# Expert loop: evacuation of the down-projection bank into `y_s` moved from ScalarE to VectorE, with its waits and the scratch of the final squares

A Trainium2 kernel in raw Bass, reviewed for correctness before it was run.

## The reference

~~~python
import jax, jax.numpy as jnp
from jax import lax
import numpy as np
D_MODEL = 1024
BATCH = 1
SEQ = 256
DEPTH = 1
N_HEADS_ATTN = 8
HEAD_DIM = 64
ROPE_DIM = HEAD_DIM // 4
ROPE_THETA = 500000.0
N_HEADS_IDX = 8
IDX_DIM = 64
TOPK_MAX = 256
Q_BLOCK = 128
N_POOL_GROUPS = 4
POOL_GROUP_DIM = 64
POOL_WINDOWS = (2, 4, 8, 16)
N_MEM = 256
N_HEADS_MEM = 4
N_BRANCHES = 3
N_EXPERTS = 32
TOP_K = 4
D_EXPERT = D_MODEL
SWIGLU_ALPHA = 1.702
SWIGLU_LIMIT = 7.0
MOE_BLOCK = 128
EPS = 1e-6
ATTN_W = N_HEADS_ATTN * HEAD_DIM
POOL_W = N_POOL_GROUPS * POOL_GROUP_DIM
MEM_W = N_HEADS_MEM * HEAD_DIM
IDXQ_W = N_HEADS_IDX * IDX_DIM
IN_SPLITS = (ATTN_W, ATTN_W, ATTN_W, IDXQ_W, IDX_DIM, N_HEADS_IDX, POOL_W, MEM_W)
IN_W = sum(IN_SPLITS)
kernel_name = "hybrid_dsa_pool_memory_moe_block"
def rmsnorm(x, g):
    xf = x.astype(jnp.float32)
    y = xf * lax.rsqrt(jnp.mean(xf * xf, axis=-1, keepdims=True) + EPS)
    return (y * g.astype(jnp.float32)).astype(x.dtype)
def partial_rope(x, pos):
    half = ROPE_DIM // 2
    inv = jnp.power(jnp.float32(ROPE_THETA), -jnp.arange(half, dtype=jnp.float32) / half)
    ang = pos.astype(jnp.float32)[:, None] * inv[None, :]
    cos = jnp.cos(ang)[None, :, None, :]
    sin = jnp.sin(ang)[None, :, None, :]
    xr = x[..., :ROPE_DIM].astype(jnp.float32)
    x1, x2 = xr[..., :half], xr[..., half:]
    rot = jnp.concatenate([x1 * cos - x2 * sin, x2 * cos + x1 * sin], axis=-1).astype(x.dtype)
    return jnp.concatenate([rot, x[..., ROPE_DIM:]], axis=-1)
def dsa_attention(q, k, v, iq, ik, iw):
    B, S = q.shape[0], q.shape[1]
    n_top = min(TOPK_MAX, S // 4)
    nb = S // Q_BLOCK
    key_pos = jnp.arange(S, dtype=jnp.int32)
    gather = jax.vmap(lambda a, i: a[i])
    ikf = ik.astype(jnp.float32)
    def to_blocks(a):
        return jnp.moveaxis(a.reshape((B, nb, Q_BLOCK) + a.shape[2:]), 1, 0)
    def block(args):
        qb, iqb, iwb, start = args
        q_pos = start + jnp.arange(Q_BLOCK, dtype=jnp.int32)
        causal = key_pos[None, :] <= q_pos[:, None]
        sc = jnp.einsum('bqhd,bsd->bqhs', iqb.astype(jnp.float32), ikf) * (IDX_DIM ** -0.5)
        sc = jnp.einsum('bqhs,bqh->bqs', jax.nn.relu(sc), iwb.astype(jnp.float32))
        sc = jnp.where(causal[None], sc, -jnp.inf)
        _, sel = lax.top_k(sc, n_top)
        k_sel = gather(k, sel)
        v_sel = gather(v, sel)
        logits = jnp.einsum('bqhd,bqkhd->bhqk', qb, k_sel).astype(jnp.float32) * (HEAD_DIM ** -0.5)
        valid = sel <= q_pos[None, :, None]
        logits = jnp.where(valid[:, None], logits, -jnp.inf)
        p = jax.nn.softmax(logits, axis=-1).astype(v.dtype)
        return jnp.einsum('bhqk,bqkhd->bqhd', p, v_sel)
    starts = jnp.arange(nb, dtype=jnp.int32) * Q_BLOCK
    out = lax.map(block, (to_blocks(q), to_blocks(iq), to_blocks(iw), starts))
    return jnp.moveaxis(out, 0, 1).reshape(B, S, -1)
def multiscale_pool(u, w_group, scale):
    B, S = u.shape[0], u.shape[1]
    ug = u.reshape(B, S, N_POOL_GROUPS, POOL_GROUP_DIM)
    cs = jnp.cumsum(ug.astype(jnp.float32), axis=1)
    cs = jnp.concatenate([jnp.zeros_like(cs[:, :1]), cs], axis=1)
    t = jnp.arange(S, dtype=jnp.int32)[:, None]
    win = jnp.array(POOL_WINDOWS, dtype=jnp.int32)[None, :]
    lo = jnp.maximum(t + 1 - win, 0)
    g_idx = jnp.arange(N_POOL_GROUPS, dtype=jnp.int32)[None, :]
    win_sum = cs[:, 1:] - cs[:, lo, g_idx]
    cnt = (t + 1 - lo).astype(jnp.float32)[None, :, :, None]
    pooled = (win_sum / cnt - ug.astype(jnp.float32)).astype(u.dtype)
    mixed = jnp.einsum('bsgc,gcd->bsgd', pooled, w_group)
    return mixed.reshape(B, S, POOL_W) * scale
def memory_attention(qm, mem_n, w_mem_kv):
    B, S = qm.shape[0], qm.shape[1]
    M = mem_n.shape[1]
    kv = mem_n @ w_mem_kv
    km = kv[..., :MEM_W].reshape(B, M, N_HEADS_MEM, HEAD_DIM)
    vm = kv[..., MEM_W:].reshape(B, M, N_HEADS_MEM, HEAD_DIM)
    q = qm.reshape(B, S, N_HEADS_MEM, HEAD_DIM)
    logits = jnp.einsum('bshd,bmhd->bhsm', q, km).astype(jnp.float32) * (HEAD_DIM ** -0.5)
    p = jax.nn.softmax(logits, axis=-1).astype(vm.dtype)
    return jnp.einsum('bhsm,bmhd->bshd', p, vm).reshape(B, S, MEM_W)
def moe(xn, w_router, b_router, w_up, b_up, w_down, b_down):
    B, S, D = xn.shape
    N = B * S
    A = N * TOP_K
    xt = xn.reshape(N, D)
    logits = (xt @ w_router + b_router).astype(jnp.float32)
    top_val, top_idx = lax.top_k(logits, TOP_K)
    gate = jax.nn.softmax(top_val, axis=-1)
    e_flat = top_idx.reshape(A).astype(jnp.int32)
    tok_flat = jnp.repeat(jnp.arange(N, dtype=jnp.int32), TOP_K)
    g_flat = gate.reshape(A)
    order = jnp.argsort(e_flat)
    e_sorted = e_flat[order]
    counts = jnp.bincount(e_flat, length=N_EXPERTS).astype(jnp.int32)
    padded = ((counts + MOE_BLOCK - 1) // MOE_BLOCK) * MOE_BLOCK
    start = jnp.cumsum(counts) - counts
    pend = jnp.cumsum(padded)
    pstart = pend - padded
    dest = pstart[e_sorted] + (jnp.arange(A, dtype=jnp.int32) - start[e_sorted])
    n_rows = A + N_EXPERTS * MOE_BLOCK
    n_blocks = n_rows // MOE_BLOCK
    row_tok = jnp.full((n_rows,), N, jnp.int32).at[dest].set(tok_flat[order])
    row_gate = jnp.zeros((n_rows,), jnp.float32).at[dest].set(g_flat[order])
    block_e = jnp.minimum(
        jnp.searchsorted(pend, jnp.arange(n_blocks, dtype=jnp.int32) * MOE_BLOCK, side='right'),
        N_EXPERTS - 1).astype(jnp.int32)
    x_pad = jnp.concatenate([xt, jnp.zeros((1, D), xt.dtype)], axis=0)
    def expert_block(args):
        rows, e = args
        hb = x_pad[rows] @ w_up[e] + b_up[e]
        glu = jnp.minimum(hb[:, :D_EXPERT], SWIGLU_LIMIT)
        lin = jnp.clip(hb[:, D_EXPERT:], -SWIGLU_LIMIT, SWIGLU_LIMIT)
        act = glu * jax.nn.sigmoid(SWIGLU_ALPHA * glu) * (lin + 1.0)
        return act @ w_down[e] + b_down[e]
    y_rows = lax.map(expert_block, (row_tok.reshape(n_blocks, MOE_BLOCK), block_e)).reshape(n_rows, D)
    y = jnp.zeros((N + 1, D), jnp.float32).at[row_tok].add(row_gate[:, None] * y_rows.astype(jnp.float32))
    return y[:N].reshape(B, S, D).astype(xn.dtype)
def setup_inputs(seed: int = 0) -> dict:
    key = jax.random.key(seed)
    ks = jax.random.split(key, 24)
    f32 = jnp.float32
    L = DEPTH
    def nrm(k, shape, fan_in):
        return jax.random.normal(k, shape, f32) * (fan_in ** -0.5)
    def gain(k, shape):
        return 1.0 + 0.05 * jax.random.normal(k, shape, f32)
    def bias(k, shape, s=0.02):
        return s * jax.random.normal(k, shape, f32)
    return {
        "x": jax.random.normal(ks[0], (BATCH, SEQ, D_MODEL), f32),
        "mem": jax.random.normal(ks[1], (BATCH, N_MEM, D_MODEL), f32),
        "norm_mix_g": gain(ks[2], (L, D_MODEL)),
        "w_in": nrm(ks[3], (L, D_MODEL, IN_W), D_MODEL),
        "w_gate": nrm(ks[4], (L, D_MODEL, N_BRANCHES * D_MODEL), D_MODEL),
        "b_gate": bias(ks[5], (L, N_BRANCHES * D_MODEL)),
        "w_proj_attn": nrm(ks[6], (L, ATTN_W, D_MODEL), ATTN_W),
        "w_proj_pool": nrm(ks[7], (L, POOL_W, D_MODEL), POOL_W),
        "w_proj_mem": nrm(ks[8], (L, MEM_W, D_MODEL), MEM_W),
        "pool_w_group": nrm(ks[9], (L, N_POOL_GROUPS, POOL_GROUP_DIM, POOL_GROUP_DIM), POOL_GROUP_DIM),
        "pool_scale": gain(ks[10], (L, POOL_W)),
        "mem_norm_g": gain(ks[11], (L, D_MODEL)),
        "w_mem_kv": nrm(ks[12], (L, D_MODEL, 2 * MEM_W), D_MODEL),
        "w_out": nrm(ks[13], (L, D_MODEL, D_MODEL), D_MODEL),
        "norm_ffn_g": gain(ks[14], (L, D_MODEL)),
        "w_router": nrm(ks[15], (L, D_MODEL, N_EXPERTS), D_MODEL),
        "b_router": bias(ks[16], (L, N_EXPERTS), 0.01),
        "w_up": nrm(ks[17], (L, N_EXPERTS, D_MODEL, 2 * D_EXPERT), D_MODEL),
        "b_up": bias(ks[18], (L, N_EXPERTS, 2 * D_EXPERT)),
        "w_down": nrm(ks[19], (L, N_EXPERTS, D_EXPERT, D_MODEL), D_EXPERT),
        "b_down": bias(ks[20], (L, N_EXPERTS, D_MODEL)),
        "norm_final_g": gain(ks[21], (D_MODEL,)),
    }
def reference(x, mem, norm_mix_g, w_in, w_gate, b_gate, w_proj_attn, w_proj_pool, w_proj_mem,
              pool_w_group, pool_scale, mem_norm_g, w_mem_kv, w_out, norm_ffn_g,
              w_router, b_router, w_up, b_up, w_down, b_down, norm_final_g):
    B, S, D = x.shape
    pos = jnp.arange(S, dtype=jnp.int32)
    split_points = tuple(int(p) for p in np.cumsum(IN_SPLITS)[:-1])
    h = x
    for l in range(DEPTH):
        xn = rmsnorm(h, norm_mix_g[l])
        proj = xn @ w_in[l]
        q, k, v, iq, ik, iw, u, qm = jnp.split(proj, split_points, axis=-1)
        q = partial_rope(q.reshape(B, S, N_HEADS_ATTN, HEAD_DIM), pos)
        k = partial_rope(k.reshape(B, S, N_HEADS_ATTN, HEAD_DIM), pos)
        v = v.reshape(B, S, N_HEADS_ATTN, HEAD_DIM)
        iq = partial_rope(iq.reshape(B, S, N_HEADS_IDX, IDX_DIM), pos)
        ik = partial_rope(ik.reshape(B, S, 1, IDX_DIM), pos)[:, :, 0]
        iw = iw * (N_HEADS_IDX ** -0.5)
        y_attn = dsa_attention(q, k, v, iq, ik, iw)
        y_pool = multiscale_pool(u, pool_w_group[l], pool_scale[l])
        y_mem = memory_attention(qm, rmsnorm(mem, mem_norm_g[l]), w_mem_kv[l])
        gates = jax.nn.sigmoid(xn @ w_gate[l] + b_gate[l]).reshape(B, S, N_BRANCHES, D)
        merged = (gates[:, :, 0] * (y_attn @ w_proj_attn[l])
                  + gates[:, :, 1] * (y_pool @ w_proj_pool[l])
                  + gates[:, :, 2] * (y_mem @ w_proj_mem[l]))
        h = h + merged @ w_out[l]
        h = h + moe(rmsnorm(h, norm_ffn_g[l]), w_router[l], b_router[l], w_up[l], b_up[l],
                    w_down[l], b_down[l])
    return rmsnorm(h, norm_final_g)
_drawn_inputs = setup_inputs
def setup_inputs(seed=0):
    import zlib
    import numpy as np
    out = dict(_drawn_inputs(seed))
    spreads = {}
    factors = {'b_gate': 3.714, 'mem_norm_g': 3.436, 'b_up': 5.587, 'b_down': 6.378}
    for name, (base, spread) in spreads.items():
        noise = np.random.default_rng([zlib.crc32(name.encode()), seed]).standard_normal(out[name].shape)
        drawn = base * np.exp(spread * noise) if base else spread * noise
        out[name] = __import__('jax').numpy.asarray(drawn.astype(out[name].dtype))
    for name, factor in factors.items():
        out[name] = (out[name] * factor).astype(out[name].dtype)
    return out
~~~

## The kernel before

This version passed the check below.

Parts that the change does not touch are left out, as marked.

~~~python
from contextlib import ExitStack
import concourse.bass as bass
from concourse import mybir
F32 = mybir.dt.float32
BF16 = mybir.dt.bfloat16
F32R = mybir.dt.float32r
I32 = mybir.dt.int32
ALU = mybir.AluOpType
ACT = mybir.ActivationFunctionType
AX = mybir.AxisListType
P = 128
S = 256
B = S // P
D = 1024
KC = D // P
M = 256
HEADS = 8
IHEADS = 8
MHEADS = 4
MPAIRS = MHEADS // 2
PAIRS = (MHEADS + HEADS) // 2
HD = 64
ROPE = 16
HALF = ROPE // 2
TOPK = S // 4
G = 4
NE = 32
TOP = 4
FE = 1024
EPS = 1e-6
ALPHA = 1.702
LIMIT = 7.0
SLOTS = 64
MAX_ROUNDS = S // SLOTS
BIG = 3.0e38
TAKEN = -3.4e38
UNSEL = -1.0e30
C_Q, C_K, C_V, C_IQ, C_IK, C_IW, C_U, C_QM = 0, 512, 1024, 1536, 2048, 2112, 2120, 2376
IN_W = 2632
A_W = C_QM - C_IK
GB = 2 * KC + 2
N_CONST = 9
RING_SLOTS = 4
RS = 4096
FRONT = ["A", "IQ", "Q", "K", "V", "QM", "KV", "G0", "G1", "G2", "G3", "G4", "G5", "PA", "PPM", "O0", "O1"]
UP_W = 2 * FE
UP_CHUNKS = D // P
DOWN_W = 2 * D
DOWN_SLOTS = FE // P // 2
DOWN0 = UP_CHUNKS * UP_W
RING_W = DOWN0 + DOWN_SLOTS * DOWN_W
PIECE_W = 2 * UP_W
UP_PIECES = UP_CHUNKS // 2
DOWN_PIECES = DOWN_SLOTS // 2
PIECES = UP_PIECES + DOWN_PIECES
WSLOTS = 11
GROUP = 8
ROUND_SKIPS = ((), (2,), (1, 10), (3, 9), (3, 8))
SLOT_OF = [s for skips in ROUND_SKIPS for s in range(WSLOTS) if s not in skips]
USES = [SLOT_OF.count(s) for s in range(WSLOTS)]
USE_OF = [SLOT_OF[:m].count(s) for m, s in enumerate(SLOT_OF)]
PIECE_BEFORE = [max(n for n in range(-GROUP * PIECES, m) if SLOT_OF[n] == s) for m, s in enumerate(SLOT_OF)]
assert UP_W == DOWN_W and len(SLOT_OF) == GROUP * PIECES and NE % GROUP == 0 and SLOT_OF[:WSLOTS] == list(range(WSLOTS))
UNITS = [(name, "rows", j) for name in ("A", "IQ", "Q", "K", "V") for j in range(KC // 2)]
UNITS += [("QM", "cols", c) for c in range(2)]
# ... lines 66 to 68 left out
P_UNIT = UNITS.index(("P", "cols", 0))
O_UNIT = UNITS.index(("O0", "rows", 0))
assert FRONT.index("PPM") == FRONT.index("PA") + 1 and FRONT.index("PA") % RING_SLOTS < RING_SLOTS - 1
XE_BANK, PUT_BANK, ACT_BANK, DOWN_BANK, XET_BANK = 2, 5, 0, 5, 1
SUM_BANKS = (3, 4, 6, 7)
UNIT_SLOTS = 3
UNIT_W = 1024
# ... lines 76 to 106 left out
JOBS = psum_jobs()
FILLED = {name: n + 1 for n, (name, _) in enumerate(JOBS)}
BANK = {name: n % 8 for n, (name, _) in enumerate(JOBS)}
OWNER = dict(JOBS)
EMPTIED = {}
# ... lines 112 to 117 left out
LAST_USE = {"KV": FILLED["vm"]}
LAST_SPLIT = {name: n + 1 for n, (name, _, _) in enumerate(UNITS)}
# ... lines 120 to 133 left out
def hybrid_layer_kernel(nc, x, mem, w_in, w_gate, w_proj_attn, w_proj_pool, w_proj_mem, gains, pool_w_group,
# ... lines 135 to 137 left out
    with ctx:
        def sb(name, shape, dt=F32):
            return ctx.enter_context(nc.sbuf_tensor(name, shape, dt))
        def sem(name):
            return ctx.enter_context(nc.semaphore(name))
# ... lines 143 to 155 left out
        gm_area = sb("gm_area", [P, 3 * KC * S + B * D])
        gate_area = at("gate_area", [P, 3 * KC, S], gm_at)
        merged_parts = at("merged_parts", [P, 2, KC, S], gm_at, F32R)
        mem_at = gm_at + 4 * 3 * KC * S
# ... lines 160 to 208 left out
        def view(area, start, *dims):
# ... lines 210 to 218 left out
            return flat
        iq_s = view(gate_area, 0, B, 512)
        q_s = view(gate_area, 1024, B, 512)
        k_s = view(gate_area, 2048, B, 512)
        iqT = view(gate_area, 3072, 4, S)
        pool_a = view(gate_area, 4096, B, G, S)
        gates = gate_area
        qmT = view(xn_area, 0, 2, S)
        kmT = view(xn_area, 512, 2, M)
# ... lines 228 to 254 left out
        g2_bc = view(yl_area, 4 * S, D)
        glu = view(gate_area, 0, FE // 2)
        lin = view(gate_area, 512, FE // 2)
        sig = view(gate_area, 1024, FE // 2)
        act_s = lin
        xeT = view(gate_area, 2048, KC // 2, P)
        actT = view(gate_area, 2560, KC // 2, P)
        sel_slot = view(gate_area, 3072, B, SLOTS)
        put = view(gate_area, 3200, B, P)
        putT = view(gate_area, 3456, B, P)
        hot = view(gate_area, 3712, SLOTS // 2).bitcast(BF16)
        wslot = [ring[:, n * PIECE_W:(n + 1) * PIECE_W] for n in range(PIECES)]
        wslot += [view(qe_area, 0, PIECE_W), view(gm_area, 4096, PIECE_W), view(xv_area, 0, PIECE_W),
                  view(my_area, 0, PIECE_W), view(pl_area, 2 * S, PIECE_W)]
        y_s = view(pT_s, 0, D // 2)
        xe_s = view(pT_s, 0, D // 2)
        unused = xe_s.bitcast(BF16)
        gf_bc = wslot[SLOT_OF[GROUP * PIECES - PIECES]][:, 0:D]
        fin = mem_s
        psum = ctx.enter_context(nc.psum_tensor("psum", [P, 8, 512], F32))
# ... lines 275 to 328 left out
        up_done = sem("up_done")
        piece_used = sem("piece_used")
        glu_ready = sem("glu_ready")
        sig_ready = sem("sig_ready")
        act_ready = sem("act_ready")
        act_turned = sem("act_turned")
        actT_ready = sem("actT_ready")
        y_ready = sem("y_ready")
        put_done = sem("put_done")
        stored = sem("stored")
# ... lines 339 to 360 left out
        def bank(name):
            return psum[:, BANK[name], :]
        def rounds_of(eng):
            return nc.values_load(rounds_i[0:1, 0:1], engines=[eng.engine], min_val=1, max_val=MAX_ROUNDS)
        @block.sync
        def _(sp):
# ... lines 367 to 437 left out
            def load_group(g, first):
                e0, n_group = g
                for m in range(first, GROUP * PIECES):
                    sp.wait_ge(piece_used, n_group * (GROUP * PIECES) + PIECE_BEFORE[m] + 1)
                    load(e0 + m // PIECES, m % PIECES, SLOT_OF[m])
            load_group((0, 0), WSLOTS)
            with sp.Fori(1, NE // GROUP) as g:
# ... lines 445 to 466 left out
        def _(act):
# ... lines 468 to 474 left out
            def squares_of(src, at, b, unused=None):
                return nc.scalar.activation(view(gate_area, 2048 + 1024 * b, D) if unused is None else unused, src[:, b, :],
                                            ACT.Square, accum_out=st[:, at + b:at + b + 1])
            def root(at):
                nc.scalar.activation(st[:, at + 4:at + 6], st[:, at:at + 2], ACT.Sqrt, bias=eps_s[:, 0:1],
                                     scale=1.0 / D).then_inc(squares, 1)
            def split(u):
# ... lines 482 to 489 left out
                src, hi, _ = unit_views(u)
                nc.scalar.activation(hi, src, ACT.Copy).then_inc(hi_ready, 1)
            act.wait_ge(got_eps, 1)
            nc.scalar.activation(warm[:], eps_s[:], ACT.Sqrt)
# ... lines 494 to 502 left out
            for j in range(4):
                t = empty(("xT", j))
                for c in range(2):
                    k = 2 * j + c
                    ins = nc.scalar.activation(xT_hi[:, k, :], t[:, c * S:(c + 1) * S], ACT.Copy, scale=gT[:, k:k + 1])
                ins.then_inc(xT_hi_ready, 1)
                if j == 1:
# ... lines 510 to 519 left out
            def copy(name, dst, part=None):
                t = empty(name)
                src_ap = t if part is None else part(t)
                nc.scalar.activation(dst, src_ap, ACT.Copy).then_inc(act_emptied, 1)
            def pair(t):
                return t.rearrange("p (c s) -> p c s", c=2)
# ... lines 526 to 592 left out
            def copy_pT(n):
                t = empty(("pT", n))
                if n >= 2:
                    act.wait_ge(bank_filled, FILLED["o", n // 2 - 1])
                if n < MHEADS:
                    nc.scalar.activation(pT_s[:, n % 2, :], t, ACT.Copy).then_inc(act_emptied, 1)
                else:
                    nc.scalar.activation(pT_s[:, n % 2, 0:S + P], t[:, 0:S + P], ACT.Copy).then_inc(act_emptied, 1)
            act.wait_ge(dve_emptied, EMPTIED["mix"])
            exps(0)
            exps(1)
            for m in range(PAIRS):
                gate(4 * m)
                gate(4 * m + 1)
                copy_pT(2 * m)
                copy_pT(2 * m + 1)
                if m + 1 < MPAIRS:
                    exps(2 * m + 2)
                    exps(2 * m + 3)
                gate(4 * m + 2)
                if MPAIRS <= m + 1 < PAIRS:
                    exps(2 * m + 2)
                    exps(2 * m + 3)
                gate(4 * m + 3)
            act.wait_ge(bank_filled, FILLED["o", PAIRS - 1])
            act.dma_start(g2_bc, norm_ffn_g.to_broadcast([P, D])).then_inc(got_late, 16)
            for f in range(KC):
                split(P_UNIT + UNIT_SLOTS + f)
                act.wait_ge(merged_ready, f + 1)
                nc.scalar.activation(merged_hi[:, f, :], bank(("br", f, 0))[:, 0:S], ACT.Copy)\
                  .then_inc(merged_hi_ready, 1)
            for u in range(O_UNIT + UNIT_SLOTS, len(UNITS)):
                split(u)
            def copy_x2T(b, hf):
                t = empty(("x2T", b, hf))
                nc.scalar.activation(x2T[:, 4 * hf:4 * hf + 4, b * P:(b + 1) * P],
                                     t.rearrange("p (k s) -> p k s", k=4), ACT.Copy).then_inc(act_emptied, 1)
            copy_x2T(0, 0)
            copy_x2T(1, 0)
            nc.scalar.activation(warm[:], eps_s[:], ACT.Sqrt)
            act.wait_ge(dve_emptied, EMPTIED["out", 0, 1])
            link(squares_of(h_s, 16, 0, unused))
            copy_x2T(0, 1)
            act.wait_ge(dve_emptied, EMPTIED["out", 1, 1])
            link(squares_of(h_s, 16, 1, unused))
            root(16)
            copy_x2T(1, 1)
            act.wait_ge(route_max, 1)
            for b in range(B):
                ins = nc.scalar.activation(gex[:, b, :], rt[:, b, TOP:], ACT.Exp, bias=rsm[:, b:b + 1])
            ins.then_inc(route_exp, 1)
            def copy_gathered(i):
                act.wait_ge(gathered, i + 1)
                nc.scalar.activation(xe_s, psum[:, XE_BANK, :], ACT.Copy).then_inc(xe_copied, 1)
            def copy_xeT(i):
                act.wait_ge(xe_turned, i + 1)
                nc.scalar.activation(xeT, psum[:, XET_BANK, :].rearrange("p (q c) -> p q c", c=P), ACT.Copy)\
                  .then_inc(xe_ready, 1)
            copy_gathered(0)
            copy_xeT(0)
            act.wait_ge(route_done, 1)
            rounds = rounds_of(act)
            with act.Fori(0, rounds) as r:
                with act.Fori(0, NE // GROUP) as g:
                    for u in range(GROUP):
                        e = g * GROUP + u
                        i = r * NE + e
                        act.wait_ge(glu_ready, i + 1)
                        nc.scalar.activation(sig, glu, ACT.Sigmoid, scale=ALPHA).then_inc(sig_ready, 1)
                        copy_gathered(i + 1)
                        act.wait_ge(put_turned, i + 1)
                        nc.scalar.activation(putT, psum[:, PUT_BANK, 0:B * P].rearrange("p (b c) -> p b c", b=B),
                                             ACT.Copy).then_inc(putT_ready, 1)
                        act.wait_ge(act_turned, i + 1)
                        nc.scalar.activation(actT, psum[:, ACT_BANK, :].rearrange("p (q c) -> p q c", c=P), ACT.Copy)\
                          .then_inc(actT_ready, 1)
                        copy_xeT(i + 1)
                        act.wait_ge(piece_used, PIECES * (i + 1))
                        nc.scalar.activation(y_s, psum[:, DOWN_BANK, :], ACT.Copy).then_inc(y_ready, 1)
            nc.scalar.activation(warm[:], eps_s[:], ACT.Sqrt)
            for b in range(B):
                act.wait_ge(put_done, 2 * (b + 1))
                both = psum[:, SUM_BANKS[2 * b]:SUM_BANKS[2 * b] + 2, :].rearrange("p a n -> p (a n)")
                nc.scalar.activation(view(gate_area, 2048 + 1024 * b, D), both, ACT.Square,
                                     accum_out=st[:, 24 + b:25 + b]).then_inc(last_squares, 1)
                act.wait_ge(last_squares, b + 1)
                nc.scalar.activation(st[:, 28 + b:29 + b], st[:, 24 + b:25 + b], ACT.Sqrt, bias=eps_s[:, 0:1],
                                     scale=1.0 / D).then_inc(squares, 1)
        @block.vector
        def _(dve):
            own = [0]
            def link(ins):
                own[0] += 1
                ins.then_inc(dve_own, 1)
                dve.wait_ge(dve_own, own[0])
            nc.vector.memset(eps_s[:], EPS).then_inc(got_eps, 1)
            def inverse_rms(at, count):
                dve.wait_ge(squares, count)
                nc.vector.reciprocal(st[:, at + 6:at + 8], st[:, at + 4:at + 6]).then_inc(inverse, 1)
                dve.wait_ge(inverse, count)
            def scale_rows(dst, src, at, count):
                inverse_rms(at, count)
                for b in range(B):
                    nc.vector.tensor_scalar(dst[:, b, :], src[:, b, :], st[:, at + 6 + b:at + 7 + b], None, ALU.mult)\
                      .then_inc(scaled, 1)
            def empty(name):
                dve.wait_ge(bank_filled, FILLED[name])
                return bank(name)
            t = empty("gains")
            nc.vector.tensor_copy(gT[:, 0:gains.shape[0]], t[:, 0:gains.shape[0]]).then_inc(dve_emptied, 1)
            scale_rows(xn_area, h_s, 0, 1)
            for j in range(4):
                t = empty(("xT", j))
                dve.wait_ge(xT_hi_ready, j + 1)
                for c in range(2):
                    k = 2 * j + c
                    ins = nc.vector.scalar_tensor_tensor(out=xT_lo[:, k, :], in0=t[:, c * S:(c + 1) * S],
                                                         scalar=gT[:, k:k + 1], in1=xT_hi[:, k, :].bitcast(F32),
                                                         op0=ALU.mult, op1=ALU.subtract)
                ins.then_inc(dve_emptied, 1)
            scale_rows(mem_s, mem_s, 8, 2)
            for b in range(B):
                t = empty(("A", b))
                o = C_U - C_IK
                nc.vector.tensor_copy(u_s[:, b, :], t[:, o:o + G * HD])
                nc.vector.tensor_copy(ik_s[:, b, 0:HD], t[:, 0:HD])
                nc.vector.tensor_copy(ik_s[:, b, HD:2 * HD], t[:, 0:HD])
                o = C_IW - C_IK
                nc.vector.tensor_scalar(iw_s[:, b, :], t[:, o:o + IHEADS], IHEADS ** -0.5, None, ALU.mult)\
                  .then_inc(dve_emptied, 1)
                dve.wait_ge(dve_emptied, EMPTIED["A", b])
            rotated = [0]
            def rotate(t, b, heads):
                v = t[:, b, :].rearrange("p (h d) -> p h d", h=heads)
                cc = rope[:, b:b + 1, 0:ROPE].to_broadcast([P, heads, ROPE])
                s1 = rope[:, b:b + 1, ROPE:ROPE + HALF].to_broadcast([P, heads, HALF])
                s2 = rope[:, b:b + 1, ROPE + HALF:2 * ROPE].to_broadcast([P, heads, HALF])
                c, s = rope_t[:, 0, 0:heads, :], rope_t[:, 1, 0:heads, :]
                nc.vector.tensor_tensor(c, v[:, :, 0:ROPE], cc, ALU.mult)
                nc.vector.tensor_tensor(s[:, :, 0:HALF], v[:, :, HALF:ROPE], s1, ALU.mult)
                link(nc.vector.tensor_tensor(s[:, :, HALF:ROPE], v[:, :, 0:HALF], s2, ALU.mult))
                nc.vector.tensor_tensor(v[:, :, 0:ROPE], c, s, ALU.add).then_inc(roped, 1)
                rotated[0] += 1
                dve.wait_ge(roped, rotated[0])
            dve.wait_ge(got_rope, 16)
            for b in range(B):
                rotate(ik_s, b, 2)
            for b in range(B):
                dve.wait_ge(act_emptied, EMPTIED["IQ", b])
                rotate(iq_s, b, HEADS)
            for j in range(4):
                t = empty(("memT", j))
                for c in range(2):
                    k = 2 * j + c
                    ins = nc.vector.tensor_scalar(memT[:, k, :], t[:, c * M:(c + 1) * M], gT[:, KC + k:KC + k + 1],
                                                  None, ALU.mult)
                ins.then_inc(dve_emptied, 1)
            for b in range(B):
                dve.wait_ge(act_emptied, EMPTIED["Q", b])
# ... lines 752 to 868 left out
            take_merged_lo(KC - 1)
            dve.wait_ge(got_late, 16)
            for hf in range(2):
                for b in range(B):
                    t = empty(("out", b, hf))
                    cols = slice(hf * 512, hf * 512 + 512)
                    nc.vector.scalar_tensor_tensor(out=h_s[:, b, cols], in0=t, scalar=0.5, in1=h_s[:, b, cols],
                                                   op0=ALU.mult, op1=ALU.add).then_inc(dve_emptied, 1)
                    dve.wait_ge(dve_emptied, EMPTIED["out", b, hf])
                    nc.vector.tensor_tensor(xn2[:, b, cols], h_s[:, b, cols], g2_bc[:, cols], ALU.mult)\
                      .then_inc(scaled, 1)
            nc.vector.memset(rt[:, :, 0:TOP], BIG)
            inverse_rms(16, 3)
            t = empty("logits")
            for b in range(B):
                ins = nc.vector.scalar_tensor_tensor(out=rt[:, b, TOP:], in0=t[:, b * NE:(b + 1) * NE],
                                                     scalar=st[:, 22 + b:23 + b], in1=br_s[:, b, :], op0=ALU.mult,
                                                     op1=ALU.add)
            ins.then_inc(dve_emptied, 1)
            dve.wait_ge(dve_emptied, EMPTIED["logits"])
            for b in range(B):
                ins = nc.vector.max(out=rt8[:, b, :], in_=rt[:, b, :])
            link(ins)
            nc.vector.tensor_scalar(rsm[:, 0:B], rt8[:, :, TOP:TOP + 1].rearrange("p b o -> p (b o)"), -1.0, None, ALU.mult)\
              .then_inc(route_max, 1)
            for b in range(B):
                ins = nc.vector.match_replace(out=rt_m[:, b, :], in_to_replace=rt8[:, b, :], in_values=rt[:, b, :],
                                              imm_value=TAKEN)
            link(ins)
            nc.vector.tensor_scalar(sel[:], rt_m[:, :, TOP:], (TAKEN - BIG) / 2, None, ALU.is_lt).then_inc(selected, 1)
            dve.wait_ge(selected, 1)
            dve.wait_ge(route_exp, 1)
            for b in range(B):
                ins = nc.vector.scalar_tensor_tensor(out=gex[:, b, :], in0=gex[:, b, :], scalar=1.0, in1=sel[:, b, :],
                                                     op0=ALU.mult, op1=ALU.mult, accum_out=rsm[:, 2 + b:3 + b])
            link(ins)
            link(nc.vector.reciprocal(rsm[:, 4:6], rsm[:, 2:4]))
            for b in range(B):
                ins = nc.vector.tensor_scalar(gts[:, b, :], gex[:, b, :], rsm[:, 4 + b:5 + b], None, ALU.mult)
            ins.then_inc(weighted, 1)
            def gather_columns(e, n):
                if n is not None:
                    dve.wait_ge(gathered, n)
                for b in range(B):
                    ins = nc.vector.tensor_scalar(sel_slot[:, b, :], iota[:, 0:SLOTS], posm[:, b, bass.ds(e, 1)],
                                                  st[:, 22 + b:23 + b], ALU.is_equal, ALU.mult)
                ins.then_inc(slots_ready, 1)
            t = empty("pos")
            pos = t[:, 0:B * NE].rearrange("p (b e) -> p b e", b=B)
            nc.vector.scalar_tensor_tensor(out=posm[:, :, 0:NE], in0=pos, scalar=1.0, in1=sel[:], op0=ALU.add,
                                           op1=ALU.mult).then_inc(dve_emptied, 1)
            dve.wait_ge(dve_emptied, EMPTIED["pos"])
            link(nc.vector.tensor_scalar(posm[:, :, 0:NE], posm[:, :, 0:NE], -1.0, None, ALU.add))
            gather_columns(0, None)
            nc.vector.tensor_scalar(rt8[:, 0, 0:MAX_ROUNDS], iota[:, 0:MAX_ROUNDS], float(SLOTS), None, ALU.mult)
            t = empty("total")
            nc.vector.reduce_max(rsm[:, 6:7], t[:, 0:NE], AX.X).then_inc(dve_emptied, 1)
            dve.wait_ge(dve_emptied, EMPTIED["total"])
            nc.vector.tensor_scalar(posm[:, :, NE:NE + 1], posm[:, :, 0:1], -float(SLOTS), None, ALU.add)
            link(nc.vector.tensor_scalar(rt8[:, 1, 0:MAX_ROUNDS], rt8[:, 0, 0:MAX_ROUNDS], rsm[:, 6:7], None,
                                         ALU.is_lt))
            link(nc.vector.reduce_sum(rsm[:, 7:8], rt8[:, 1, 0:MAX_ROUNDS], AX.X))
            nc.vector.tensor_copy(rounds_i[:, :], rsm[0:1, 7:8]).then_inc(route_done, 1)
            nc.vector.memset(putT, 0.0).then_inc(putT_ready, 1)
            dve.wait_ge(xe_turned, 1)
            nc.vector.memset(y_s, 0.0).then_inc(y_ready, 1)
            dve.wait_ge(route_done, 1)
            rounds = rounds_of(dve)
            link_base = own[0]
            with dve.Fori(0, rounds) as r:
                with dve.Fori(0, NE // GROUP) as g:
                    for u in range(GROUP):
                        e = g * GROUP + u
                        i = r * NE + e
                        gather_columns(e + 1, i + 1)
                        dve.wait_ge(y_ready, i + 1)
                        for b in range(B):
                            nc.vector.tensor_scalar(put[:, b, :], iota[:], posm[:, b, bass.ds(e, 1)],
                                                    gts[:, b, bass.ds(e, 1)], ALU.is_equal, ALU.mult)
                        nc.vector.tensor_copy(hot[0:96, :], expert_b[:, bass.ds(e, 1)].to_broadcast([96, SLOTS]))\
                          .then_inc(put_ready, 1)
                        dve.wait_ge(glu_done, i + 1)
                        nc.vector.tensor_scalar(glu, psum[:, 0, :], LIMIT, None, ALU.min).then_inc(glu_ready, 1)
                        dve.wait_ge(up_done, i + 1)
                        nc.vector.tensor_scalar(lin, psum[:, 1, :], LIMIT, -LIMIT, ALU.min, ALU.max).then_inc(lin_ready, 1)
                        dve.wait_ge(lin_ready, 2 * i + 1)
                        nc.vector.scalar_tensor_tensor(out=lin, in0=lin, scalar=1.0, in1=glu, op0=ALU.add, op1=ALU.mult)\
                          .then_inc(lin_ready, 1)
                        dve.wait_ge(sig_ready, i + 1)
                        dve.wait_ge(lin_ready, 2 * i + 2)
                        nc.vector.tensor_tensor(act_s, lin, sig, ALU.mult).then_inc(act_ready, 1)
                nc.vector.tensor_scalar(posm[:], posm[:], -float(SLOTS), None, ALU.add).then_inc(dve_own, 1)
                dve.wait_ge(dve_own, link_base + r + 1)
            for b in range(B):
                dve.wait_ge(squares, 4 + b)
                nc.vector.reciprocal(st[:, 30 + b:31 + b], st[:, 28 + b:29 + b]).then_inc(inverse, 1)
                dve.wait_ge(inverse, 4 + b)
                dve.wait_ge(put_done, 2 * (b + 1))
                dve.wait_ge(got_late, 32)
                for hf in range(2):
                    cols = slice(hf * 512, hf * 512 + 512)
                    nc.vector.scalar_tensor_tensor(out=fin[:, b, cols], in0=psum[:, SUM_BANKS[2 * b + hf], :],
                                                   scalar=st[:, 30 + b:31 + b], in1=gf_bc[:, cols], op0=ALU.mult,
                                                   op1=ALU.mult).then_inc(g_final, 1)
        @block.tensor
        def _(pe):
            def fill(name):
                n = FILLED[name] - 1
                if n >= 8:
                    prev, who = JOBS[n - 8]
                    pe.wait_ge(emptied[who], EMPTIED[prev])
                return bank(name)
            def done(ins):
                ins.then_inc(bank_filled, 1)
            def keep_busy(t, count):
                for _ in range(count):
                    nc.tensor.matmul(t[:, 3 * P:4 * P], ones[:], ones[:], start=True, stop=True)
            pe.wait_ge(ones_set, 1)
            keep_busy(psum[:, 7, :], 11)
            pe.wait_ge(got_ident, 16)
            pe.wait_ge(got_gains, 16)
            t = fill("gains")
            n = gains.shape[0]
            done(nc.tensor.transpose(t[:, 0:n], graw[0:n, :], ident[0:n, 0:n]))
            def transposes(kind, src, count_sem, count):
                for j in range(4):
                    t = fill((kind, j))
                    for c in range(2):
                        k = 2 * j + c
                        for b in range(B):
                            if j == 0 and c == 0 and count_sem is not None:
                                pe.wait_ge(count_sem, count + b)
                            ins = nc.tensor.transpose(t[:, c * S + b * P:c * S + (b + 1) * P],
                                                      src[:, b, k * P:(k + 1) * P], ident[:])
                    done(ins)
            keep_busy(psum[:, 7, :], 9)
            transposes("xT", xn_area, scaled, 1)
            n_unit = [0]
            def next_unit():
                u = n_unit[0]
                n_unit[0] += 1
                pe.wait_ge(lo_ready, u + 1)
                return unit_views(u)[1:]
            def three_passes(t, lhs, rhs, first, last):
                for n, (a, b) in enumerate(((0, 0), (0, 1), (1, 0))):
                    ins = nc.tensor.matmul(t, lhs[a], rhs[b], start=(first and n == 0), stop=(last and n == 2))
                return ins
            def project(name, cols):
                t = [fill((name, b)) for b in range(B)]
                for j in range(KC // 2):
                    if name == "A":
                        pe.wait_ge(dve_emptied, EMPTIED["xT", j])
                    hi, lo = next_unit()
                    for i in range(2):
                        k = 2 * j + i
                        for b in range(B):
                            s = slice(b * P, (b + 1) * P)
                            ins = three_passes(t[b][:, 0:cols], (xT_hi[:, k, s], xT_lo[:, k, s]),
                                               (hi[:, i, :], lo[:, i, :]), k == 0, k == KC - 1)
                            if k == KC - 1:
                                done(ins)
                    if j < KC // 2 - 1:
                        ins.then_inc(unit_used, 1)
            project("A", A_W)
            project("IQ", 512)
            transposes("memT", mem_s, scaled, 3)
            project("Q", 512)
# ... lines 1036 to 1227 left out
            def begin_sum(b):
                for hf in range(2):
                    bank_free(SUM_BANKS[2 * b + hf])
                    pe.wait_ge(dve_emptied, EMPTIED["out", b, hf])
                    nc.tensor.matmul(psum[:, SUM_BANKS[2 * b + hf], :], ident[:], h_s[:, b, hf * 512:hf * 512 + 512],
                                     start=True, stop=False)
            begin_sum(0)
# ... lines 1235 to 1242 left out
            def gather(n):
                pe.wait_ge(slots_ready, n + 1)
                for b in range(B):
                    for hf in range(2):
                        ins = nc.tensor.matmul(psum[hf * SLOTS:(hf + 1) * SLOTS, XE_BANK, :], sel_slot[:, b, :],
                                               xn2[:, b, hf * 512:hf * 512 + 512], start=(b == 0), stop=(b == B - 1))
                ins.then_inc(gathered, 1)
            def turn_gathered(n):
                pe.wait_ge(xe_copied, n + 1)
                for q in range(KC // 2):
                    ins = nc.tensor.transpose(psum[:, XET_BANK, q * P:(q + 1) * P], xe_s[:, q * P:(q + 1) * P], ident[:])
                ins.then_inc(xe_turned, 1)
            def put_back(n, last=False):
                pe.wait_ge(y_ready, n + 1)
                pe.wait_ge(putT_ready, n + 1)
                for j in range(4):
                    b, hf = j // 2, j % 2
                    part = slice(hf * SLOTS, (hf + 1) * SLOTS)
                    ins = nc.tensor.matmul(psum[:, SUM_BANKS[j], :], putT[part, b, :], y_s[part, :], start=False, stop=last)
                    if last:
                        ins.then_inc(put_done, 1)
            bank_free(XE_BANK)
            gather(0)
            bank_free(XET_BANK)
            keep_busy(psum[:, XET_BANK, :], 3)
            turn_gathered(0)
            pe.wait_ge(dve_emptied, EMPTIED["total"])
# ... lines 1270 to 1275 left out
            def piece(u, n, n_group):
                m = u * PIECES + n
                s = SLOT_OF[m]
                pe.wait_ge(got_piece[s], 16 * (n_group * USES[s] + USE_OF[m] + 1))
                return wslot[s]
            with pe.Fori(0, rounds) as r:
                with pe.Fori(0, NE // GROUP) as g:
                    n_group = r * (NE // GROUP) + g
                    for u in range(GROUP):
# ... lines 1285 to 1288 left out
                        for k in range(UP_CHUNKS):
# ... lines 1290 to 1292 left out
                            for c in range(2):
                                for lo, col in tiles:
                                    at = col + FE * c
                                    lhsT = xeT[:, k % 4, (k // 4) * SLOTS:(k // 4 + 1) * SLOTS]
                                    ins = nc.tensor.matmul(psum[lo:lo + SLOTS, c, :], lhsT, w[:, at:at + 512],
                                                           start=(k == 0), stop=False)
                                if k == UP_CHUNKS - 1:
                                    if c == 1:
                                        ins.then_inc(piece_used, 1)
                                    else:
                                        pe.wait_ge(put_ready, i + 1)
                                    for lo, col in tiles:
                                        at = col + FE * c
                                        bias_ins = nc.tensor.matmul(psum[lo:lo + SLOTS, c, :], hot[0:96, :],
                                                                    b_part[0:96, at:at + 512], start=False, stop=True)
                                    bias_ins.then_inc(up_done if c == 1 else glu_done, 1)
                            if k % 2 == 1 and k < UP_CHUNKS - 1:
                                ins.then_inc(piece_used, 1)
                        gather(i + 1)
                        for b in range(B):
                            ins = nc.tensor.transpose(psum[:, PUT_BANK, b * P:(b + 1) * P], put[:, b, :], ident[:])
                        ins.then_inc(put_turned, 1)
                        pe.wait_ge(act_ready, i + 1)
                        for q in range(KC // 2):
                            ins = nc.tensor.transpose(psum[:, ACT_BANK, q * P:(q + 1) * P], act_s[:, q * P:(q + 1) * P],
                                                      ident[:])
                        ins.then_inc(act_turned, 1)
                        turn_gathered(i + 1)
                        pe.wait_ge(actT_ready, i + 1)
                        for j in range(DOWN_SLOTS):
                            w = piece(u, UP_PIECES + j // 2, n_group)[:, j % 2 * DOWN_W:(j % 2 + 1) * DOWN_W]
                            for t_ in range(2):
                                for c in range(2):
                                    at = t_ * D + 512 * c
                                    f = 2 * j + t_
                                    lhsT = actT[:, f % 4, (f // 4) * SLOTS:(f // 4 + 1) * SLOTS]
                                    ins = nc.tensor.matmul(psum[c * SLOTS:(c + 1) * SLOTS, DOWN_BANK, :], lhsT,
                                                           w[:, at:at + 512], start=(f == 0), stop=(f == KC - 1))
                            if j % 2 == 1:
                                ins.then_inc(piece_used, 1)
                            if j == 0:
                                for c in range(2):
                                    at = UP_W + 512 * c
                                    nc.tensor.matmul(psum[c * SLOTS:(c + 1) * SLOTS, DOWN_BANK, :], hot[0:96, :],
                                                     b_part[0:96, at:at + 512], start=False, stop=False)
            put_back(NE * rounds, True)
def shape_constants():
    import numpy as np
    f = np.float32
    iota = np.tile(np.arange(SLOTS, dtype=f), (P, P // SLOTS))
# ... lines 1343 to 1354 left out
    expert = np.tile(np.eye(NE, dtype=f), (3, 1))
    return {"ident": np.eye(P, dtype=f), "iota": iota, "before": before, "causal": causal, "rope": rope,
            "pool": pool, "expert": expert}
_INS = ["x", "mem", "w_in", "w_gate", "w_proj_attn", "w_proj_pool", "w_proj_mem", "gains", "pool_w_group", "w_mem_kv",
        "w_out", "norm_ffn_g", "w_router", "b_router", "w_up", "b_up", "w_down", "b_down", "norm_final_g",
        "c_ident", "c_iota", "c_before", "c_causal", "c_rope", "c_pool", "c_expert"]
def kernel(**inputs):
# ... lines 1362 to 1376 left out
    for name in _INS:
        a = data[name]
        arrays[f"in_{name}"] = a
        args.append(nc.dram_tensor(f"in_{name}", a.shape, mybir.dt.from_np(a.dtype), kind="ExternalInput").ap())
    args.append(nc.dram_tensor("out_0", (1, S, D), F32, kind="ExternalOutput").ap())
# ... lines 1382 to 1385 left out
~~~

## The change

The per-expert copy of the down-projection result from PSUM into `y_s` moves from ScalarE to VectorE, which is idle at that point. VectorE now waits on `piece_used` itself at the end of each expert, so its former wait on `y_ready` before building `put` and `hot` is dropped. ScalarE no longer has a semaphored instruction after its last `copy_xeT`, so the discarded output of the final Square moves to the `glu`/`lin` columns, which are free by then.

~~~diff
--- before.py
+++ after.py
@@ -666,15 +666,13 @@
                         act.wait_ge(act_turned, i + 1)
                         nc.scalar.activation(actT, psum[:, ACT_BANK, :].rearrange("p (q c) -> p q c", c=P), ACT.Copy)\
                           .then_inc(actT_ready, 1)
                         copy_xeT(i + 1)
-                        act.wait_ge(piece_used, PIECES * (i + 1))
-                        nc.scalar.activation(y_s, psum[:, DOWN_BANK, :], ACT.Copy).then_inc(y_ready, 1)
             nc.scalar.activation(warm[:], eps_s[:], ACT.Sqrt)
             for b in range(B):
                 act.wait_ge(put_done, 2 * (b + 1))
                 both = psum[:, SUM_BANKS[2 * b]:SUM_BANKS[2 * b] + 2, :].rearrange("p a n -> p (a n)")
-                nc.scalar.activation(view(gate_area, 2048 + 1024 * b, D), both, ACT.Square,
+                nc.scalar.activation(view(gate_area, 0, D), both, ACT.Square,
                                      accum_out=st[:, 24 + b:25 + b]).then_inc(last_squares, 1)
                 act.wait_ge(last_squares, b + 1)
                 nc.scalar.activation(st[:, 28 + b:29 + b], st[:, 24 + b:25 + b], ACT.Sqrt, bias=eps_s[:, 0:1],
                                      scale=1.0 / D).then_inc(squares, 1)
@@ -940,9 +938,8 @@
                     for u in range(GROUP):
                         e = g * GROUP + u
                         i = r * NE + e
                         gather_columns(e + 1, i + 1)
-                        dve.wait_ge(y_ready, i + 1)
                         for b in range(B):
                             nc.vector.tensor_scalar(put[:, b, :], iota[:], posm[:, b, bass.ds(e, 1)],
                                                     gts[:, b, bass.ds(e, 1)], ALU.is_equal, ALU.mult)
                         nc.vector.tensor_copy(hot[0:96, :], expert_b[:, bass.ds(e, 1)].to_broadcast([96, SLOTS]))\
@@ -956,8 +953,10 @@
                           .then_inc(lin_ready, 1)
                         dve.wait_ge(sig_ready, i + 1)
                         dve.wait_ge(lin_ready, 2 * i + 2)
                         nc.vector.tensor_tensor(act_s, lin, sig, ALU.mult).then_inc(act_ready, 1)
+                        dve.wait_ge(piece_used, PIECES * (i + 1))
+                        nc.vector.tensor_copy(y_s, psum[:, DOWN_BANK, :]).then_inc(y_ready, 1)
                 nc.vector.tensor_scalar(posm[:], posm[:], -float(SLOTS), None, ALU.add).then_inc(dve_own, 1)
                 dve.wait_ge(dve_own, link_base + r + 1)
             for b in range(B):
                 dve.wait_ge(squares, 4 + b)
~~~

## The check

The check is the build for the chip, then a run in the instruction-level simulator with its race detector on. The run must end, and the outputs must be finite and agree with the reference within bounds. The ways it can end:

A. it passes
B. a data race: two accesses to the same memory (SBUF, PSUM or DRAM) that nothing orders, a PSUM bank conflict among them
C. a semaphore race: a wait that different increments can meet, or an increment or clear that is not ordered with a wait and can change what the wait sees
D. deadlock or hang: instructions wait on each other for ever, whether the build finds the cycle, the simulator stops, or the run times out
E. NaN or inf turns up in an output or on the way
F. wrong values: finite, but they differ from the reference by more than the check allows
G. a read of memory that was never written or still holds another tile's data, or an access out of bounds
H. the build refuses the kernel: no space, an operand or instruction that the hardware rules do not allow, or a check of the builder such as low-precision accumulation
I. the chip stops the program with an error

## The review, before the run

**`y_s` and `xe_s` (least trusted).** Both are `view(pT_s, 0, D // 2)`, the same bytes. They now have two writers: ScalarE in `copy_gathered` and VectorE in the new `tensor_copy`.

- In trip i, ScalarE writes `xe_s`. PE waits `xe_copied` and reads it in `turn_gathered(i + 1)`, then runs the down matmuls. VectorE waits `dve.wait_ge(piece_used, PIECES * (i + 1))`. The last increment of the trip sits on the j = 3 down matmul, after those transposes in PE order. Both the ScalarE write and the PE read precede the VectorE write.
- In the other direction, `put_back` waits `y_ready` n + 1 and reads `y_s`. The in-loop call is in omitted lines. It must precede `gather(i + 1)` in PE order, because the passing version also let ScalarE overwrite these bytes after waiting only on `gathered`. So VectorE write, PE read, `gathered` and ScalarE write form a chain.
- The first `memset(y_s, 0.0)` and the copy of trip 0 are ordered through `put_back(0)` and `piece_used`.

**`piece_used` counts.** PIECES = 4 + 2 = 6. Each expert gives k = 1, 3, 5 (three), k = 7 with c = 1 (one), and j = 1, 3 (two), which is six. `PIECES * (i + 1)` is met exactly by the last down matmul, with i = r * NE + e running over all rounds. Only PE increments it.

**`y_ready` counts.** The memset gives 1 and each expert gives 1. The final `put_back(NE * rounds, True)` needs NE * rounds + 1, which matches. All increments now come from one engine in order.

**The dropped VectorE wait.** It protected `put`, `hot` and `lin` against PE reads of the previous trip. VectorE has now passed `piece_used` 6·i before trip i. That follows the `put` transposes, the `act_s` transposes and both bias matmuls that read `hot`. At i = 0 the old wait saw only VectorE's own memset. `gts` and `posm` are still covered by the later `link(...)` calls and `route_done`.

**PSUM bank 5** (`PUT_BANK` and `DOWN_BANK`). ScalarE's `putT` read comes before `actT_ready`, which PE awaits before the down matmuls. VectorE reads after the last of them. The next `put` transposes follow `put_back`, which waits for the `y_ready` of that read. No two engines meet there. Banks 0 and 1 keep their orders through `actT_ready`, `xe_ready` and `act_ready`.

**The dropped ScalarE wait.** `actT` is rewritten after the next `act_turned`, `xeT` after `xe_turned`, and `putT` after `put_turned`. Each follows the PE reads in order, so `piece_used` is not needed on ScalarE.

**Scratch of the final squares.** The old columns 2048–3072 include `xeT`. Its last ScalarE write now has no later ScalarE increment that anything waits on, so staying there would leave an unordered write after write. The new columns 0–1024 are `glu` and `lin`. Their last users are ordered through `act_ready` and `act_turned`, the latter awaited by ScalarE, and again through `put_done`. The b = 1 write follows `act.wait_ge(last_squares, b + 1)` of b = 0. The ring extension in `gm_area` starts at 4096, so it does not overlap.

**Deadlock.** Before its new wait, VectorE has already issued `slots_ready` for expert i + 1, `put_ready`, `glu_ready` and `act_ready`. PE therefore needs only ScalarE and DMA to reach the last down matmul. ScalarE's `copy_xeT(i + 1)` needs only PE. No cycle.

**Operands and numerics.** Both sides of the copy are [128, 512]. One PSUM input on VectorE is allowed. All 128 partitions of the bank are written, by two halves of 64. The copy is plain fp32, so values do not change. The register expression in the wait is the one ScalarE used.

Chances: A 92, B 4, C 1, D 1, E 0.3, F 0.5, G 0.4, H 0.7, I 0.1.

Forecast: A

## The result

The version passed the check. It also gave the right result on a Trainium2 chip.

## An earlier try

An earlier version of this change failed with a data race:

~~~text
RaceCondition: Single-core race (core 0)
WRITE(gate_area_53) without proper synchronization with prior op WRITE(gate_area_53) which is Activation instruction #361, but this WRITE is only synchronized with Activation instructions through #360.
Prior Instruction I-1805 : ACT Activation wait:S[xe_turned]>=R[Activation_tmp_1796] out=[dt.float32@gate_area_53_set+2048:[[6144, 128], [1, 512]]] in=[dt.float32@psum_set+512:[[4096, 128], [1, 512]], 0, 1, 0] func=ActivationFunctionType.Copy  update:S[xe_ready]++1
Current Instruction I-1812 : ACT Activation wait:S[put_done]>=2 out=[dt.float32@gate_area_53_set+2048:[[6144, 128], [1, 1024]], dt.float32@st_set+24:[[32, 128], [1, 1]]] in=[dt.float32@psum_set+1536:[[4096, 128], [1, 1024]], 0, 1, 0] func=ActivationFunctionType.Square  update:S[last_squares]++1
~~~

From that version to this one:

~~~diff
--- before.py
+++ after.py
@@ -665,19 +665,19 @@
                                              ACT.Copy).then_inc(putT_ready, 1)
                         act.wait_ge(act_turned, i + 1)
                         nc.scalar.activation(actT, psum[:, ACT_BANK, :].rearrange("p (q c) -> p q c", c=P), ACT.Copy)\
                           .then_inc(actT_ready, 1)
                         copy_xeT(i + 1)
             nc.scalar.activation(warm[:], eps_s[:], ACT.Sqrt)
             for b in range(B):
                 act.wait_ge(put_done, 2 * (b + 1))
                 both = psum[:, SUM_BANKS[2 * b]:SUM_BANKS[2 * b] + 2, :].rearrange("p a n -> p (a n)")
-                nc.scalar.activation(view(gate_area, 2048 + 1024 * b, D), both, ACT.Square,
+                nc.scalar.activation(view(gate_area, 0, D), both, ACT.Square,
                                      accum_out=st[:, 24 + b:25 + b]).then_inc(last_squares, 1)
                 act.wait_ge(last_squares, b + 1)
                 nc.scalar.activation(st[:, 28 + b:29 + b], st[:, 24 + b:25 + b], ACT.Sqrt, bias=eps_s[:, 0:1],
                                      scale=1.0 / D).then_inc(squares, 1)
         @block.vector
         def _(dve):
             own = [0]
             def link(ins):
                 own[0] += 1
~~~

## Which parts matter

Each of these was run through the same check:

- the change without its part at lines 670 to 671 (from `act.wait_ge(piece_used, PIECES * (i + 1))`) of the kernel before: failed with a data race ("PsumBankConflict: PSUM bank conflict (core 0): Activation READ(psum) and the earlier DVE READ(psum) both use PSUM bank 5, partitions 0-31, and nothing orders them: the earlier instruction is DVE instruction #318 and engine Activation is only synchronized with DVE instructions through #317. Two engines may not access one 2048-byte PSUM bank within the same 32-partition quadrant at the same time, reads included and whether or not their bytes overlap (here partitions 0-127 on DVE and 0-127 on Activation): the bank is one single-ported RAM per partition and ")
- the change without its part at lines 944 to 944 (from `dve.wait_ge(y_ready, i + 1)`) of the kernel before: passed the check
- the change without its part at lines 960 to 960 (from `nc.vector.tensor_scalar(posm[:], posm[:], -float(SLOTS), None, ALU.add`) of the kernel before: failed with a data race ("RaceCondition: Single-core race (core 0) / WRITE(gate_area_53) without proper synchronization with prior op READ(gate_area_53) which is PE instruction #1479, but this WRITE is only synchronized with PE instructions through #1478. / Prior Instruction I-4613 :  PE Matmult out=[dt.float32@psum_set+2560:[[4096, 128], [1, 128]]] in=[dt.float32@ident_set:[[128, 128], [1, 128]], dt.float32@gate_area_53_set+3200:[[6144, 128], [1, 128]]] start_tensor_calc=True stop_tensor_calc=True is_transpose=True tile_size=(128, 128) tile_position=(0, 0) ")

## Why

**Bytes of the discarded squares.** This is the place an earlier try decides. There the `tensor_copy` was already on VectorE, but the final Square still wrote from `2048 + 1024 * b`. The tool reported its write against the `copy_xeT` write, Activation #361, with ordering known only through #360.

The cause is the last `copy_xeT(i + 1)`. It increments `xe_ready`, but no further trip waits for that value. Before the change, the ScalarE copy into `y_s` came after it and incremented `y_ready`. `put_back` waits for that, and `put_done` carries the order back to ScalarE. Moving the copy removed that last link.

The new scratch, `view(gate_area, 0, D)`, covers `glu` (0–511) and `lin` (512–1023). Neither is written by ScalarE in the loop.
- VectorE's last write there is `act_s`, before its `act_ready`.
- PE's last read is the `act_s` transposes, before `act_turned`, which ScalarE awaits. `put_done` covers them again.
- ScalarE's own Sigmoid read of `glu` precedes `sig_ready`, which VectorE awaits before `act_ready`.
- The b = 1 write follows `act.wait_ge(last_squares, b + 1)` of b = 0.

**`put` and the new wait.** `put` is read by two PE transposes that come after `gather(i + 1)`. At the next trip `gather_columns(e + 1, i + 1)` waits only for the gather. What protects `put` is `dve.wait_ge(piece_used, PIECES * (i + 1))`: each expert gives six increments (k = 1, 3, 5; k = 7 with c = 1; j = 1, 3), the last on a down matmul after those transposes.

The run without the added VectorE lines shows the loss. It reports a write to `gate_area` against a PE transpose reading offset 3200, which is `put`, with PE known one instruction short of it. The printed text does not show the writing instruction; VectorE's next build of `put` is the writer that fits.

**The dropped wait on `y_ready`.** The run that kept it passed, and so did the version that drops it, so for this check its removal is neither needed nor harmful. From the second trip on VectorE has already passed `piece_used` for the earlier expert, and its own copy then raises `y_ready`.

**Bank 5 (`PUT_BANK` and `DOWN_BANK`).** VectorE reads the down result and raises `y_ready`. `put_back` waits for it, later PE work writes the transposes of `put`, and ScalarE reads them after `put_turned`. Leaving ScalarE's old copy in place broke this: both engines read the bank after the same `piece_used` value, and the tool reported a PSUM bank conflict. That run also doubles the increments of `y_ready`; what would have followed is not shown.

**`y_s` and `xe_s` share bytes.** ScalarE's write, the transposes of `turn_gathered`, the down matmuls and VectorE's write form one chain through `xe_copied` and `piece_used`. The return chain needs `put_back` ahead of `gather` in PE order. The loop's call is among the lines left out, so this rests on the pass.

**Not settled.** No run isolates the `piece_used` wait from the copy it guards, since both were left out together. No timing is shown, so whether the move is faster is open.

## On a chip

The version gave the right result on a Trainium2 chip, so the values are not in doubt for that run. A single correct run does not show that every timing is safe; that rests on the semaphore chains in the code. The Trainium skill's PSUM page says two engines in one bank and quadrant at the same time are not arbitrated and raise an error, which is why the order on bank 5 matters there too.

## The review in hindsight

The forecast was right, and two steps decided it. On the scratch the review wrote that the last ScalarE write of `xeT` "now has no later ScalarE increment that anything waits on, so staying there would leave an unordered write after write". The earlier try failed in exactly that way.

On the dropped wait it argued that VectorE "has now passed `piece_used` 6·i before trip i", which follows the `put` transposes. The run without the added lines lost that order on `put`, and the run that kept the old wait passed.

Its least trusted place was `y_s` and `xe_s`, which it argued through and which held, while the scratch, `put` and bank 5 are where the shown runs broke. Its bank 5 argument was sound for the version under review, in which the old ScalarE copy is gone.

## What to carry to other kernels

When an instruction moves to another engine, list what its old semaphore increment ordered besides its own data, earlier writes of the same engine included. Look hardest at the last trip, where the next trip's wait never comes. For a buffer rewritten each trip, find the wait that follows its last reader, because a wait on an instruction just before that reader does not cover it. Two engines that read the same quadrant of one PSUM bank after the same wait, with nothing else to order them, can conflict even though both only read.
